# A change to a kernel

A Trainium2 kernel in Tile. Each change is traced through the code before it is run; then its result is given, and at the end why.

## The inputs

From the reference program:

~~~python
D_MODEL = 1024
BATCH = 1
SEQ = 512
DEPTH = 2
CTX_LEN = 256
GRID_W = 64
HEAD_DIM = 64
N_Q_HEADS = 8
N_KV_HEADS = 2
Q_PER_KV = N_Q_HEADS // N_KV_HEADS
ATTN_WIDTH = N_Q_HEADS * HEAD_DIM
KV_WIDTH = N_KV_HEADS * HEAD_DIM
WINDOW = 128
Q_BLOCK = 128
ROPE_BASE = 10000.0
ROPE_PAIRS_PER_AXIS = HEAD_DIM // 4
CONV_WIDTH = 256
CONV_K = 3
SSM_WIDTH = 256
SSM_GROUP = 16
SSM_GROUPS = SSM_WIDTH // SSM_GROUP
SSM_STATE = 64
MIX_WIDTH = ATTN_WIDTH + CONV_WIDTH + SSM_WIDTH
IN_WIDTH = ATTN_WIDTH + 2 * KV_WIDTH + 3 * CONV_WIDTH + SSM_WIDTH
D_FF = 4 * D_MODEL
N_MOD = 6
EPS = 1e-6
NEG_INF = -1e30
kernel_name = 'hybrid_dit_parallel_groups'
_drawn_inputs = setup_inputs
def setup_inputs(seed: int = 0) -> dict:
    key = jax.random.key(seed)
    ks = jax.random.split(key, 24)
    f32 = jnp.float32
    nrm = lambda k, shape, s: jax.random.normal(k, shape, f32) * s
    lam_im_base = jnp.pi * jnp.arange(SSM_STATE, dtype=f32)
    return {
        'x': nrm(ks[0], (BATCH, SEQ, D_MODEL), 1.0),
        'c': nrm(ks[1], (BATCH, D_MODEL), 1.0),
        'ctx': nrm(ks[2], (BATCH, CTX_LEN, D_MODEL), 1.0),
        'c_ctx': nrm(ks[3], (D_MODEL,), 1.0),
        'w_ada': nrm(ks[4], (DEPTH, D_MODEL, N_MOD * D_MODEL), 0.5 * D_MODEL ** -0.5),
        'b_ada': nrm(ks[5], (DEPTH, N_MOD * D_MODEL), 0.02),
        'norm_g': 1.0 + nrm(ks[6], (DEPTH, 4, D_MODEL), 0.02),
        'w_in': nrm(ks[7], (DEPTH, D_MODEL, IN_WIDTH), D_MODEL ** -0.5),
        'conv_w': nrm(ks[8], (DEPTH, CONV_K, CONV_WIDTH), CONV_K ** -0.5),
        'attn_sink': nrm(ks[9], (DEPTH, N_Q_HEADS), 0.5),
        'ssm_lam_re': -0.5 + nrm(ks[10], (DEPTH, 2, SSM_GROUPS, SSM_STATE), 0.01),
        'ssm_lam_im': lam_im_base + nrm(ks[11], (DEPTH, 2, SSM_GROUPS, SSM_STATE), 0.01),
        'ssm_log_dt': jax.random.uniform(ks[12], (DEPTH, 2, SSM_GROUPS), f32,
                                         minval=math.log(1e-3), maxval=math.log(1e-1)),
        'ssm_b_re': nrm(ks[13], (DEPTH, 2, SSM_GROUPS, SSM_STATE, SSM_GROUP), (2 * SSM_GROUP) ** -0.5),
        'ssm_b_im': nrm(ks[14], (DEPTH, 2, SSM_GROUPS, SSM_STATE, SSM_GROUP), (2 * SSM_GROUP) ** -0.5),
        'ssm_c_re': nrm(ks[15], (DEPTH, 2, SSM_GROUPS, SSM_GROUP, SSM_STATE), (2 * SSM_STATE) ** -0.5),
        'ssm_c_im': nrm(ks[16], (DEPTH, 2, SSM_GROUPS, SSM_GROUP, SSM_STATE), (2 * SSM_STATE) ** -0.5),
        'ssm_d': nrm(ks[17], (DEPTH, SSM_WIDTH), 1.0),
        'w_glu': nrm(ks[18], (DEPTH, SSM_WIDTH, SSM_WIDTH), SSM_WIDTH ** -0.5),
        'b_glu': nrm(ks[19], (DEPTH, SSM_WIDTH), 0.02),
        'w_out': nrm(ks[20], (DEPTH, MIX_WIDTH, D_MODEL), MIX_WIDTH ** -0.5),
        'w_mlp_in': nrm(ks[21], (DEPTH, D_MODEL, D_FF), D_MODEL ** -0.5),
        'w_mlp_out': nrm(ks[22], (DEPTH, D_FF, D_MODEL), D_FF ** -0.5),
    }
def setup_inputs(seed=0):
    import zlib
    import numpy as np
    out = dict(_drawn_inputs(seed))
    spreads = {}
    factors = {'norm_g': 2.816,
     'attn_sink': 64.0,
     'ssm_lam_re': 64.0,
     'ssm_lam_im': 34.744,
     'ssm_log_dt': 39.72,
     'ssm_b_re': 50.28,
     'ssm_b_im': 48.576,
     'ssm_c_re': 50.552,
     'ssm_c_im': 49.072,
     'b_glu': 64.0}
    for name, (base, spread) in spreads.items():
        noise = np.random.default_rng([zlib.crc32(name.encode()), seed]).standard_normal(out[name].shape)
        drawn = base * np.exp(spread * noise) if base else spread * noise
        out[name] = __import__('jax').numpy.asarray(drawn.astype(out[name].dtype))
    for name, factor in factors.items():
        out[name] = (out[name] * factor).astype(out[name].dtype)
    return out
~~~

## The kernel

This version passes the check below. Parts that the changes do not touch are left out, as marked.

~~~python
import numpy as np
from contextlib import ExitStack
import concourse.bass as bass
import concourse.tile as tile
from concourse import mybir
F32 = mybir.dt.float32
F32R = mybir.dt.float32r
BF16 = mybir.dt.bfloat16
I32 = mybir.dt.int32
AF = mybir.ActivationFunctionType
OP = mybir.AluOpType
AX = mybir.AxisListType
P = 128
D = 1024
NL = 512
NCX = 256
NT = NL + NCX
NEG = -1e30
MAGIC = 12582912.0
TS = 8
NCH = NT // TS
CCH = NCX // TS
LCH = NL // TS
def consts():
# ... lines 25 to 31 left out
    ar, ac = row[:, None] * fr, col[:, None] * fr
# ... lines 33 to 70 left out
def bc(ap, axis, n):
    return ap.unsqueeze(axis).to_broadcast(list(ap.shape[:axis]) + [n] + list(ap.shape[axis:]))
def ssm_params(E, a):
    nc, tc = E.nc, E.tc
    V, G = nc.vector, nc.gpsimd
    cst = E.cst
    E.pw = cst.tile([P, 2, 32, 9], F32, name="ssm_pw")
    E.fz = cst.tile([P, 2, 32], F32, name="ssm_fz")
    E.w8 = cst.tile([P, 2, 32], F32, name="ssm_w8")
    E.r8 = cst.tile([P, 32], F32, name="ssm_r8")
    with tc.tile_pool(name="prm", bufs=1) as pool:
        cnt = [0]
        eng = [V]
# ... lines 84 to 101 left out
        def mul(x, y, o=None):
            return tt(x, y, OP.mult, o)
        def add(x, y, o=None):
# ... lines 105 to 115 left out
        def pow2(kf):
            b = ts(kf, 127.0, OP.add)
# ... lines 118 to 122 left out
        def exp(x):
            x = ts(x, 126.0, OP.min, -126.0, OP.max)
            kf = rnd(x, 1.4426950408889634)
            r = stt(kf, -0.693359375, x, OP.mult, OP.add)
            r = stt(kf, 2.12194440e-4, r, OP.mult, OP.add)
            q = horner(r, [1 / 5040, 1 / 720, 1 / 120, 1 / 24, 1 / 6, 0.5, 1.0])
            p = ts(q, 1.0, OP.add)
            k1 = rnd(kf, 0.5)
            k2 = sub(kf, k1)
            return mul(mul(p, pow2(k1)), pow2(k2))
        def sincos(t):
            n = rnd(t, 0.6366197723675814)
            r = t
            rest = np.pi / 2
            for k in range(5):
# ... lines 138 to 140 left out
                r = stt(n, -float(part), r, OP.mult, OP.add)
            z = mul(r, r)
            q = ts(z, -1.9515295891e-4, OP.mult, 8.3321608736e-3, OP.add)
            q = mul(q, z)
            q = stt(q, -1.6666654611e-1, z, OP.add, OP.mult)
            s = stt(q, 1.0, r, OP.add, OP.mult)
            q = ts(z, 2.443315711809948e-5, OP.mult, -1.388731625493765e-3, OP.add)
            q = mul(q, z)
            q = stt(q, 4.166664568298827e-2, z, OP.add, OP.mult)
            q = stt(q, -0.5, z, OP.add, OP.mult)
            c = ts(q, 1.0, OP.add)
            ni = new(I32)
            V.tensor_copy(ni, n)
            n1 = ts(n, 1.0, OP.add)
# ... lines 155 to 163 left out
            even = ts(odd, -1.0, OP.mult, 1.0, OP.add)
            ss = ts(bit(ni, 2), -1.0, OP.mult, 1.0, OP.add)
            cs_ = ts(bit(n1i, 2), -1.0, OP.mult, 1.0, OP.add)
            so = mul(add(mul(s, even), mul(c, odd)), ss)
            co = mul(add(mul(c, even), mul(s, odd)), cs_)
            return so, co
        def cmul(ar, ai, br, bi, o_r, o_i, shape):
            t1, t2, t3, t4 = (new(shape=shape) for _ in range(4))
            mul(ar, br, t1)
            mul(ai, bi, t2)
            mul(ar, bi, t3)
            mul(ai, br, t4)
            sub(t1, t2, o_r)
            add(t3, t4, o_i)
        lp = new(shape=(P, 96))
        nc.sync.dma_start(lp, a["ssm_prm"])
        lr, li, ld = lp[:, 0:32], lp[:, 32:64], lp[:, 64:96]
# ... lines 181 to 195 stand in the diff
        pw = E.pw
        V.memset(pw[:, 0, :, 0], 1.0)
        V.memset(pw[:, 1, :, 0], 0.0)
        mul(r, cs, pw[:, 0, :, 1])
        mul(r, sn, pw[:, 1, :, 1])
        for m in (1, 2, 4):
            def bcst(ap):
                return ap if m == 1 else bc(ap, 2, m)
            src = (lambda q: pw[:, q, :, 1:1 + m]) if m > 1 else (lambda q: pw[:, q, :, 1])
# ... lines 205 to 211 stand in the diff
        mul(cr, den, E.fz[:, 0])
        mul(ci, den, E.fz[:, 1])
        r2 = mul(r, r)
        r4 = mul(r2, r2)
        mul(r4, r4, E.r8)
        ur, ui = cs, sn
        for k in range(3):
            o_r, o_i = (E.w8[:, 0], E.w8[:, 1]) if k == 2 else (new(), new())
            cmul(ur, ui, ur, ui, o_r, o_i, (P, 32))
            ur, ui = o_r, o_i
def ssm_load(E, a, l):
    nc = E.nc
    S = Env()
    S.b = E.mp.tile([P, 2, 16, 16], F32, name="ssm_b", tag="T3", bufs=2)
    S.bb = E.mp.tile([P, 2, 16, 16], F32, name="ssm_bb", tag="ssm_bb", bufs=1)
    S.c = E.mp.tile([P, 2, 2, P], F32, name="ssm_c", tag="ssm_c", bufs=1)
    nc.sync.dma_start(S.b, a["ssm_b"][l])
    nc.sync.dma_start(S.c, a["ssm_c"][l])
    nc.vector.tensor_scalar(out=S.c[:, 1], in0=S.c[:, 1], scalar1=-1.0, scalar2=None, op0=OP.mult)
    lc = slice(l * 16, l * 16 + 16)
    fr, fi = bc(E.fz[:, 0, lc], 2, 16), bc(E.fz[:, 1, lc], 2, 16)
    t1 = E.mp.tile([P, 16, 16], F32, name="ssm_t", tag="ssm_y", bufs=2)
    t2 = E.mp.tile([P, 16, 16], F32, name="ssm_t", tag="ssm_y", bufs=2)
    V = nc.vector
    V.tensor_mul(t1, S.b[:, 0], fr)
    V.tensor_mul(t2, S.b[:, 1], fi)
    V.tensor_sub(S.bb[:, 0], t1, t2)
    t1 = E.mp.tile([P, 16, 16], F32, name="ssm_t", tag="ssm_y", bufs=2)
    t2 = E.mp.tile([P, 16, 16], F32, name="ssm_t", tag="ssm_y", bufs=2)
    V.tensor_mul(t1, S.b[:, 1], fr)
    V.tensor_mul(t2, S.b[:, 0], fi)
    V.tensor_add(S.bb[:, 1], t1, t2)
    S.dd = E.mp.tile([16, 16, 16], F32, name="ssm_dd", tag="ssm_dd", bufs=1)
    dv = a["ssm_d"][l].rearrange("(o g i) -> o g i", o=1, g=16)
# ... lines 246 to 282 stand in the diff
    U = {}
    cb = E.mp.tile([P, 2, 2, 4, 2, 16], F32, name="ssm_cb", tag="ssm_cb", bufs=1)
    G.memset(cb, 0.0)
# ... lines 286 to 292 stand in the diff
        c0 = (l * 2 + d) * 8 + half * 4
        b0 = d * 8 + half * 4
        cs = slice(c0, c0 + 4)
        bs = slice(b0, b0 + 4)
        u.cs = cs
        x = E.xa([P, 2, 4, 8, 16])
# ... lines 299 to 314 stand in the diff
            pt = E.pt(E.ps)
            for k in range(4):
                nc.tensor.transpose(pt[:, k * P:(k + 1) * P], x[:, q, k].rearrange("p m j -> p (m j)"), E.ident)
            E.copy(xt[:, q].rearrange("p k c -> p (k c)"), pt)
        u.xt = xt
    for d in range(2):
        pk = E.pt(E.ps)
        for k in range(4):
            ok = pk[:, k * 32:(k + 1) * 32]
            rr = cb[:, 0, d, k].rearrange("p g i -> p (g i)")
            ri = cb[:, 1, d, k].rearrange("p g i -> p (g i)")
# ... lines 326 to 330 left out
            if d == 0:
                yy = U[1].x
                rr = cb[:, 0, 1, k].rearrange("p g i -> p (g i)")
                ri = cb[:, 1, 1, k].rearrange("p g i -> p (g i)")
# ... lines 335 to 338 left out
        ks = E.mp.tile([P, 8, 16], F32, name="ssm_k", tag="ssm_k", bufs=1)
        E.copy(ks.rearrange("p g i -> p (g i)"), pk[:, :P])
        st = E.strips[l]
        if d == 0:
            V.tensor_add(ks[:16], ks[:16], S.dd[:, half * 8:half * 8 + 8])
            E.bdma(st[7:15, :, half].rearrange("m j c -> (m j) c"), ks.rearrange("p g i -> p (g i)"))
        else:
            E.bdma(st[0:7, :, half].rearrange("m j c -> (m j) c"), ks[:112].rearrange("p g i -> p (g i)"))
    return U
def ssm_tm(E, l, half):
    tr = E.mp.tile([P, 8, 8, 16], F32, name="ssm_tr", tag="A4", bufs=E.na4)
    tm = E.mp.tile([P, 8, 8, 16], F32, name="ssm_tm", tag="ssm_tm", bufs=1)
    st = E.strips[l]
    E.bdma(tr.rearrange("p t g i -> p t (g i)"),
           bass.AP(tensor=st.tensor, offset=st.offset + half * P, ap=[[256, P], [4096, 8], [1, P]]))
    E.copy(tm, tr.rearrange("p t g i -> p g t i"))
# ... lines 355 to 361 stand in the diff
    yield
    for half in range(2):
        U = ssm_mats(E, S, 1, half)
        for d in range(2):
            E.bdma(E.sp_x[half, d], U[d].xt.rearrange("p q k c -> p (q k c)"))
        yield
        for d in range(2):
            ssm_out_mat(E, S, U[d], half, d)
# ... lines 370 to 379 stand in the diff
    for d in range(2):
        u = U[d] = Env()
        c0 = (2 + d) * 8 + half * 4
        u.cs = slice(c0, c0 + 4)
        u.xt = E.mp.tile([P, 2, 4, P], F32, name="ssm_xt", tag="B4", bufs=E.nb4)
        E.bdma(u.xt.rearrange("p q k c -> p (q k c)"), E.sp_x[half, d])
    for d in range(2):
        U[d].o = E.mp.tile([P, 2, 4, 8, 16], F32, name="ssm_o", tag="B4", bufs=E.nb4)
        E.bdma(U[d].o.rearrange("p q k t i -> p (q k t i)"), E.sp_o[half, d])
    return U
def ssm_out_mat(E, S, u, half, d):
    nc = E.nc
    V, G = nc.vector, nc.gpsimd
    cs = u.cs
    sl = slice(1, 9) if d == 0 else slice(8, 0, -1)
    pr, pi = bc(E.pw[:, 0, cs, sl], 3, 16), bc(E.pw[:, 1, cs, sl], 3, 16)
    pn = slice(half * 64, half * 64 + 64)
    cr = bc(S.c[:, 0, d, pn].rearrange("p (a i) -> p a i", i=16), 2, 8)
    ci = bc(S.c[:, 1, d, pn].rearrange("p (a i) -> p a i", i=16), 2, 8)
    o = E.mp.tile([P, 2, 4, 8, 16], F32, name="ssm_o", tag="B4", bufs=E.nb4)
# ... lines 400 to 409 stand in the diff
    nc = E.nc
    V, G = nc.vector, nc.gpsimd
    sp = {}
    for d in range(2):
        u = U[d]
        c0 = 0 if d == 0 else CCH
        pd = [E.pt(E.ps) for _ in range(2)]
        for q in range(2):
            for k in range(4):
                for g in range(2):
                    nc.tensor.matmul(pd[q][g * 64:g * 64 + 64, k * NCH:(k + 1) * NCH],
                                     u.xt[:, q, k, g * 64:g * 64 + 64],
                                     u_t[:, half * 8 + 2 * k + g, c0:c0 + NCH], start=True, stop=True)
# ... lines 423 to 443 stand in the diff
        if d == 0:
            zs, off = slice(0, n), 1
            G.memset(s[:, :, :, 0:1], 0.0)
# ... lines 447 to 460 stand in the diff
    return sp
def ssm_read(E, U, tm, sp, u_t, half, y_d, lat_only):
    nc = E.nc
    V = nc.vector
    lo = CCH if lat_only else 0
    n = NCH - lo
    pys = [E.pt(E.ps) for _ in range(2)]
    for k in range(4):
        def out(g):
            return pys[g][:, k * n:(k + 1) * n]
        for g in range(2):
            g8 = 2 * k + g
            nc.tensor.matmul(out(g), tm[:, g8].rearrange("p t i -> p (t i)"), u_t[:, half * 8 + g8, lo:NCH], start=True, stop=False,
                             skip_group_check=True)
        for d in range(2):
            for q in range(2):
                for g in range(2):
                    rows = slice(g * 64, g * 64 + 64)
                    nc.tensor.matmul(out(g), U[d].o[rows, q, k].rearrange("p t i -> p (t i)"),
                                     sp[d][rows, q, k, lo:NCH], start=False, stop=d == 1 and q == 1,
                                     skip_group_check=True)
    for b, py in enumerate(pys):
# ... lines 483 to 491 stand in the diff
        E.bdma(y_d[:, :, g0:g0 + 7:2, lo:NCH].rearrange("t i g c -> (t i) g c"), gl)
def ssm_glu(E, pool, a, l, y_d, lat_only, put):
    nc = E.nc
    V = nc.vector
    lo = CCH if lat_only else 0
    n = NCH - lo
    wg = E.t2([P, 2, 256])
    nc.sync.dma_start(wg.rearrange("p k c -> p (k c)"), a["w_glu"][l])
    bg = E.bglu[:, 2 * l:2 * l + 2]
    for th in range(2):
        tsl = slice(th * 4, th * 4 + 4)
        yc = []
        for k in range(2):
            y = pool.tile([P, 4, NCH], F32, name="glu_y", tag="p3", bufs=E.np3)[:, :, :n]
            E.bdma(y, y_d[tsl, k * 8:(k + 1) * 8, :, lo:NCH].rearrange("t i g c -> (i g) t c"))
            yc.append(y)
        for m in range(2):
# ... lines 509 to 512 left out
            sg = pool.tile([P, 4, NCH], F32, name="glu_s", tag="p3", bufs=E.np3)[:, :, :n]
            nc.scalar.activation(sg, o, AF.Tanh, bias=bg[:, m:m + 1], scale=0.25)
            V.tensor_scalar(out=sg, in0=sg, scalar1=0.25, scalar2=0.25, op0=OP.mult, op1=OP.add)
            put(m, th, sg, yc[m], lo)
def setup(E, tc, a):
    E.tc, E.nc = tc, tc.nc
    E.copy = lambda o, i: E.nc.scalar.copy(o, i)
    E.bdma = lambda o, i: E.nc.sync.dma_start(o, i)
    E.pt = lambda tag: E.pp.tile([P, 1024 if tag == 'q' else 512], F32, name="ps_" + tag, tag=E.pb[tag][1],
                                 bufs=E.pb[tag][0])
    E.f4 = lambda shape, dt=F32: E.f4p.tile(shape, dt, name="f4", tag="f4", bufs=E.nf4)
    E.t2 = lambda shape, dt=F32: E.sm.tile(shape, dt, name="t2", tag="t2", bufs=4)
    E.g4 = lambda shape, dt=F32: E.g4p.tile(shape, dt, name="g4", tag="g4", bufs=E.ng4)
    E.p3 = lambda shape, dt=F32: E.ap.tile(shape, dt, name="p3", tag="p3", bufs=E.np3)
def rsqrt_mean(E, ss, tag="rs"):
    V = E.nc.vector
# ... lines 529 to 532 left out
        V.tensor_scalar(out=o, in0=x, scalar1=s1, scalar2=s2, op0=op0, op1=op1)
    ts(v, ss, 1.0 / D, OP.mult, 1e-6, OP.add)
    V.tensor_scalar(out=t.bitcast(I32), in0=v.bitcast(I32), scalar1=1, scalar2=None, op0=OP.logical_shift_right)
    ts(z.bitcast(I32), t.bitcast(I32), -1.0, OP.mult, float(0x5F1FFFF9), OP.add)
# ... lines 537 to 544 left out
    V.scalar_tensor_tensor(out=z, in0=t, scalar=2.38924456, in1=z, op0=OP.subtract, op1=OP.mult)
    zvz()
    ts(r, t, -0.375 * k ** 5, OP.mult, 1.25 * k ** 3, OP.add)
    V.tensor_mul(r, r, t)
    V.scalar_tensor_tensor(out=r, in0=r, scalar=1.875 * k, in1=z, op0=OP.subtract, op1=OP.mult)
    return r
def wtile(E, shape, dt=F32):
    return E.wp.tile(shape, dt, name="w", tag="w", bufs=E.nw)
def wload(E, views):
    nc = E.nc
    raws, out = [], []
    for v in views:
        raws.append(wtile(E, [P, 1024]))
        nc.sync.dma_start(raws[-1], v)
# ... lines 559 to 565 stand in the diff
    return [[x.rearrange("p (k c) -> p k c", k=k) for x in hl] for hl in wload(E, [w[b0 + i] for i in range(n)])]
def w_out_load(E, l, half):
    return [x for b in (0, 2) for x in blocks(E, E.a["w_out"][l, half], b, 2, 2)]
# ... lines 569 to 572 left out
def sq_sum(E, x, acc, dump=None):
    if dump is None:
        dump = E.sm.tile([P, 512], BF16, name="dump", tag="dump", bufs=2)[:, :x.shape[1]]
    E.nc.scalar.activation(dump, x, AF.Square, accum_out=acc)
def new_ss(E):
    return E.sm.tile([P, 2, 2], F32, name="ss", tag="ss", bufs=6)
def residual(E, hs, fs, r, dst, first=None, last=False):
    nc = E.nc
    ss = E.sm.tile([P, 2], F32, name="ss2", tag="ss2", bufs=4)
    for k, (h, f) in enumerate(zip(hs, fs)):
        for x, cs in ([(f, slice(0, D))] if first is None else [(first[k], slice(0, 512)), (f[:, 512:], slice(512, D))]):
            nc.vector.scalar_tensor_tensor(out=h[:, cs], in0=x, scalar=r[:, k:k + 1], in1=h[:, cs], op0=OP.mult,
                                           op1=OP.add)
        nc.sync.dma_start(dst[k], h)
        if k and last:
            nc.vector.tensor_tensor_reduce(out=f, in0=h, in1=h, scale=1.0, scalar=0.0, op0=OP.mult, op1=OP.add,
# ... lines 589 to 592 left out
    for k, (h, f) in enumerate(zip(hs, fs)):
        if k and last:
            nc.vector.tensor_scalar(out=f, in0=h, scalar1=r[:, k:k + 1], scalar2=None, op0=OP.mult)
        else:
            nc.scalar.mul(f, h, r[:, k:k + 1])
class Cols:
# ... lines 599 to 602 left out
    def __call__(self, q, kc, ts=slice(None)):
        return self.t[q][kc // self.per][:, kc % self.per, ts]
def transpose_mod(E, xn, w, A, sh, dst, ts=slice(None), tag='m', mode=None, ks=range(8)):
# ... lines 606 to 608 left out
    for k in ks:
        pt = E.pt(tag)[:, :n]
        for i, x in enumerate(xn):
            nc.tensor.transpose(pt[:, i * P:(i + 1) * P], x[:, k * P:(k + 1) * P], E.ident)
        a_, s_ = A[:, w, k:k + 1], sh[:, w, k:k + 1]
# ... lines 614 to 628 stand in the diff
    nc = E.nc
    E.cT = E.cst.tile([P, 8, 32], F32, name="cT")
    E.vecs = E.cst.tile([P, 64], F32, name="vecs")
    E.bglu = E.cst.tile([P, 4], F32, name="bglu")
    nc.sync.dma_start(E.vecs, a["vecs"])
    t = E.sm.tile([P, 16], F32, name="c_t")
    nc.scalar.activation(t, E.vecs[:, :16], AF.Tanh, scale=0.5)
    nc.vector.tensor_scalar(out=t, in0=t, scalar1=0.5, scalar2=0.5, op0=OP.mult, op1=OP.add)
# ... lines 637 to 640 left out
def ada_layer(E, a, l):
# ... lines 642 to 645 left out
    M.gd = E.tc.dram_tile([2, 2, D], F32, name=f"gd{l}")
    return M
def ada_slice(E, a, M, l, s):
    nc = E.nc
    V = nc.vector
    for kc in range(8):
        raw = [wtile(E, [P, 1024]) for _ in range(2)]
        for k in range(2):
            c0 = s * 2048 + k * 1024
            nc.sync.dma_start(raw[k], a["w_ada"][l, kc * P:(kc + 1) * P, c0:c0 + 1024])
        if kc == 0:
            pa = E.pt('a')
        for k in range(2):
            for b in range(4):
                nc.tensor.matmul(pa[32 * b:32 * b + 32, k * 256:(k + 1) * 256], E.cT[:, kc],
                                 raw[k][:, b * 256:(b + 1) * 256], start=kc == 0 and k == 0, stop=kc == 7,
# ... lines 662 to 668 stand in the diff
    V.tensor_add(rows, rows, pa)
    pt = E.pt('a')
    for q in range(4):
        nc.tensor.transpose(pt[:, q * P:(q + 1) * P], rows[:, q * P:(q + 1) * P], E.ident)
# ... lines 673 to 675 left out
    if s != 1:
        k = 0 if s == 0 else 1
        o = 8 if s == 0 else 0
        V.scalar_tensor_tensor(out=M.A[k], in0=M.mod[s][:, :, o:o + 8], scalar=1.0, in1=bc(M.gpre[:, k], 1, 2),
                               op0=OP.add, op1=OP.mult)
    if s != 0:
        k = s - 1
        gp = E.t2([P, 512])[:, :256]
        nc.gpsimd.memset(gp, 0.0)
        for b in range(4):
            gv = a["norm_g"][l, 1 + 2 * k, b * 256:(b + 1) * 256].rearrange("(o c) -> o c", o=1)
            nc.sync.dma_start(gp[32 * b:32 * b + 2], gv.to_broadcast([2, 256]))
        V.tensor_mul(gp, gp, rows[:, k * 256:(k + 1) * 256])
        for b in range(4):
            nc.sync.dma_start(M.gd[k, :, b * 256:(b + 1) * 256], gp[32 * b:32 * b + 2])
def ada_half(E, a, M, l, h, rows):
    nc = E.nc
    V = nc.vector
# ... lines 694 to 700 stand in the diff
                             start=kc == 0, stop=kc == 7)
    rows = rows[:, h]
    V.tensor_add(rows, rows, pa[:, :256])
    pt = E.pt('a')
    for q in range(2):
        nc.tensor.transpose(pt[:, q * P:(q + 1) * P], rows[:, q * P:(q + 1) * P], E.ident)
# ... lines 707 to 710 left out
    ks = slice(h * 4, h * 4 + 4)
    V.scalar_tensor_tensor(out=M.A[0][:, :, ks], in0=mv[:, :, 1], scalar=1.0, in1=bc(M.gpre[:, 0, ks], 1, 2),
                           op0=OP.add, op1=OP.mult)
def load_gate(E, M, k, w):
    g = E.f4([P, D])
    E.nc.sync.dma_start(g, M.gd[k, w:w + 1].to_broadcast([P, D]))
    return g
def attn_q(E, kv, q):
# ... lines 719 to 725 left out
    for e in range(2):
        a_, b_ = slice(64 * e, 64 * e + 64), slice(64 - 64 * e, 128 - 64 * e)
        nc.scalar.copy(qs[a_, :, e], pv[a_])
        nc.vector.tensor_sub(qs[b_, :, e], pv[a_], qs[a_, :, e].bitcast(F32))
    return qs
def attn_scores(E, blk, kv, qs, lat, kt):
    nc = E.nc
    V = nc.vector
# ... lines 734 to 739 left out
    mx, nm, sm, es = (st[:, k] for k in range(4))
    for i in range(4):
# ... lines 742 to 744 left out
        if nl:
            rk = slice(keys[0] * P, (keys[0] + nl) * P)
# ... lines 747 to 750 left out
        V.tensor_tensor_reduce(out=p[i][:, :nk * P], in0=pq[:, l0:768],
                               in1=E.mask[:, moff:moff + nk].rearrange("p a b -> p (a b)"), scale=0.125,
                               scalar=-3e38, op0=OP.add, op1=OP.max, accum_out=mx[:, i:i + 1])
    h4 = slice(kv * 4, kv * 4 + 4)
    V.scalar_tensor_tensor(out=nm, in0=mx, scalar=-1.0, in1=E.nsink[:, h4], op0=OP.mult, op1=OP.min)
# ... lines 756 to 763 left out
        V.tensor_scalar(out=p[i][:, :nk * P], in0=p[i][:, :nk * P], scalar1=sm[:, i:i + 1], scalar2=None,
                        op0=OP.mult)
    return p, keys
def attn_values(E, kv, p, keys, v, mix):
    nc = E.nc
    V = nc.vector
    nk = len(keys)
    pts = E.ap.tile([P, 5, 512], F32, name="pts", tag="pts", bufs=1)
    for j in range(nk):
# ... lines 773 to 775 left out
        (V.tensor_copy if j % 2 else E.copy)(pts[:, j], pt)
    po = E.pt('t')
    for j in range(nk):
        vv = v[:, keys[j], kv * 64:(kv + 1) * 64]
        pr = pts[:, j].rearrange("p (a e t) -> p a e t", a=2, e=2)
        for e in range(2):
            nc.tensor.matmul(po[e * 64:(e + 1) * 64, :256], vv, pr[:, :, e], start=j == 0, stop=j == nk - 1)
    pv = po[:, :256].rearrange("p (a t) -> p a t", a=2)
    mh, ml = mix(0), mix(1)
    nc.scalar.copy(mh, pv)
    V.tensor_sub(ml, pv, mh.bitcast(F32))
def rope(E, out, src, t, nh):
    nc = E.nc
    V = nc.vector
    C, S = E.rope[:, t, 0], E.rope[:, t, 1]
    sv = src.rearrange("p (h x) -> p h x", h=nh)
    ov = out.rearrange("p (h x) -> p h x", h=nh)
    V.tensor_mul(ov, sv, bc(C, 1, nh))
# ... lines 794 to 797 left out
    for f in range(2):
        V.tensor_mul(t4[:, :, :, f], s4[:, :, :, 1 - f], bc(S4[:, :, f], 1, nh))
    nc.gpsimd.tensor_add(out, out, tmp[:, :nh * 64])
def hybrid_kernel(tc, a, out):
    E = Env()
    setup(E, tc, a)
# ... lines 804 to 816 stand in the diff
        E.sm = ctx.enter_context(tc.tile_pool(name="sm", bufs=1))
        E.wp = ctx.enter_context(tc.tile_pool(name="wp", bufs=1))
        E.f4p = ctx.enter_context(tc.tile_pool(name="f4p", bufs=1))
        E.ident = E.cst.tile([P, P], F32, name="ident")
        nc.sync.dma_start(E.ident, a["k_ident"])
        E.strips = [tc.dram_tile([15, 16, 2, P], F32, name=f"strips{l}") for l in range(2)]
        E.a, E.out = a, out
        E.h_in = [a["x"][0, t * P:(t + 1) * P] for t in range(4)] + [a["ctx"][0, t * P:(t + 1) * P] for t in range(2)]
        hd = tc.dram_tile([3, 6, P, D], F32, name="h_d")
        E.h_d = [[E.h_in[t] for t in range(6)]] + [[hd[k, t] for t in range(6)] for k in range(3)]
        E.Ms = [None, None]
# ... lines 828 to 833 left out
    E.pb = {tag: (n, f"{i}{tag}") for i, (tag, n) in enumerate(bufs.items())}
    return E.tc.tile_pool(name="ps" + name, bufs=1, space=bass.MemoryType.PSUM, reuse_waits="tile")
def block(E, l, cols):
    tc, nc, a = E.tc, E.nc, E.a
    with psum_phase(E, f"w{l}", s=3, a=1, m=4) as E.pp, \
# ... lines 839 to 849 stand in the diff
            tc.tile_pool(name=f"prep{l}", bufs=1, reuse_waits="tile") as E.mp:
        E.ps, E.nb4 = 'a', 2
        E.xa = E.f4
# ... lines 853 to 857 left out
def startup(E):
    nc, a = E.nc, E.a
    V, G = nc.vector, nc.gpsimd
# ... lines 861 to 864 left out
    E.Ms = [ada_layer(E, a, l) for l in range(2)]
# ... lines 866 to 872 left out
    for t in (4, 5, 0, 1, 2, 3):
        if t % 2:
            nc.scalar.mul(xs[t], xs[t], r[:, t:t + 1])
        else:
# ... lines 877 to 883 stand in the diff
    for h in range(2):
        ada_half(E, a, M, 0, h, rows)
        if h:
# ... lines 887 to 890 left out
        for w in (1, 0):
            if h == 0:
                cols[w] = Cols(E, E.f4, NCX if w else NL)
# ... lines 894 to 902 stand in the diff
    for kc in ks:
        mm3(E.nc, pt, wh[:, kc], wl[:, kc], A(0, kc), A(1, kc), kc == 0, kc == 7)
def u_proj(E, l, cols, tag, order):
    nc = E.nc
    E.u_d = E.tc.dram_tile([8, 16, 16, P], F32, name=f"u_d{l}")
# ... lines 908 to 920 left out
    for part in parts:
        for sg, m, h in part:
# ... lines 923 to 927 left out
            if sg == 0:
                nc.scalar.copy(us[m][:, :, CCH:NCH], v)
            else:
                nc.scalar.copy(us[m][:, :, :CCH], v)
                nc.vector.tensor_copy(us[m][:, :, NCH:], v)
        yield
    for m in range(2):
        E.bdma(E.u_d[:, m * 8:(m + 1) * 8].rearrange("t i g c -> (i g) t c"), us[m])
def phase_w(E, l, cols):
    nc, a, tc = E.nc, E.a, E.tc
    V, G = nc.vector, nc.gpsimd
# ... lines 939 to 942 left out
    y_d = tc.dram_tile([8, 16, 16, NCH], F32, name=f"y_d{l}")
# ... lines 944 to 952 left out
        pt = E.pt('m')[:, :n]
        cols_proj(E, pt, w, m, A)
        return pt
# ... lines 956 to 966 stand in the diff
    zs, mC = {}, {}
    nsg = 2 if both else 1
    def conv(part, w):
        for m in range(2):
            if part == "cc":
                zs[m] = E.f4([P, 516 + NCX])
                G.memset(zs[m], 0.0)
            for sg in range(nsg):
# ... lines 975 to 977 left out
                z = zs[m]
                if part == "cc":
                    nc.scalar.copy(z[:, o + 1:o + n + 1], pt)
                elif part == "cx":
                    V.tensor_mul(z[:, o + 1:o + n + 1], z[:, o + 1:o + n + 1], pt)
# ... lines 983 to 989 stand in the diff
                else:
                    if sg == 0:
                        mC[m] = [E.f4([P, NT], F32R) for _ in range(2)]
                    cs = slice(NL if sg else 0, (NL if sg else 0) + n)
# ... lines 994 to 1013 stand in the diff
        U1 = ssm_fill(E, 1)
        s1 = ssm_scan(E, S, U1, u_t, l, 1, not both)
        conv("cc", wcc)
        ssm_read(E, U0, t0, s0, u_t, 0, y_d, not both)
    t1 = ssm_tm(E, l, 1)
# ... lines 1019 to 1021 left out
    ssm_read(E, U1, t1, s1, u_t, 1, y_d, not both)
    step(sn[4])
    conv("cb", wcb)
    st = Env()
    st.mC, st.y_d = mC, y_d
    return st
def phase_a(E, l, cols, st):
    nc, a = E.nc, E.a
    V, G = nc.vector, nc.gpsimd
# ... lines 1031 to 1033 left out
    E.mask = E.ap.tile([P, 9, P], F32, name="mask")
    E.rope = E.ap.tile([P, 4, 2, 64], F32, name="ropet")
    nc.sync.dma_start(E.mask, a["k_mask"])
    nc.sync.dma_start(E.rope, a["k_rope"])
    E.nsink = E.sm.tile([P, 8], F32, name="nsink", tag="nsink", bufs=1)
    sv = a["attn_sink"][l].rearrange("(o c) -> o c", o=1)
    nc.sync.dma_start(E.nsink, sv.to_broadcast([P, 8]))
    V.tensor_scalar(out=E.nsink, in0=E.nsink, scalar1=-1.0, scalar2=None, op0=OP.mult)
# ... lines 1042 to 1044 left out
    def rows_proj(t, ws, n):
# ... lines 1046 to 1048 left out
        for wh, wl in ws:
            for k in range(wh.shape[1]):
                js = slice(j * P, (j + 1) * P)
# ... lines 1052 to 1054 left out
    for grp in ((4, 5), (0, 1, 2, 3)):
        ks = []
        for t in grp:
            pt = rows_proj(t, wkv, 256)
            nc.scalar.copy(vt[:, t], pt[:, P:])
            k = E.p3([P, 2, 2, 64])
            if t < 4:
                kr = E.p3([P, P])
                rope(E, kr, pt[:, :P], t, 2)
                G.tensor_copy(k, bc(kr.rearrange("p (h x) -> p h x", h=2), 2, 2))
            else:
                V.tensor_copy(k, bc(pt[:, :P].rearrange("p (h x) -> p h x", h=2), 2, 2))
            ks.append(k)
        for kv in range(2):
            pt = E.pt('t')
            n = len(grp) * P
            for i, k in enumerate(ks):
                nc.tensor.transpose(pt[:, i * P:(i + 1) * P], k[:, kv].rearrange("p e x -> p (e x)"), E.ident)
            ts = slice(0, NL) if len(grp) == 4 else slice(NL, NT)
            nc.scalar.copy(kt[0][:, kv, ts], pt[:, :n])
# ... lines 1075 to 1092 left out
        for c0, c1, cs in (((CCH, NCH, slice(0, NL)), (0, CCH, slice(NL, NT))) if both else ((0, LCH, slice(0, NL)),)):
# ... lines 1094 to 1155 left out
    V, G = nc.vector, nc.gpsimd
# ... lines 1157 to 1195 left out
def phase_mlp(E, l, cols):
    nc, a = E.nc, E.a
    V, G = nc.vector, nc.gpsimd
# ... lines 1199 to 1211 left out
    def mlp1(h1, c, w, sg, part=None):
# ... lines 1213 to 1220 left out
        V.scalar_tensor_tensor(out=s, in0=pt, scalar=0.0, in1=s, op0=OP.max, op1=OP.mult)
        hi, lo = (h1[sg][q](c)[:, ts] for q in range(2))
# ... lines 1223 to 1232 left out
    for g in range(8):
# ... lines 1234 to 1262 left out
        for t in order:
# ... lines 1264 to 1279 left out
            for hf in range(2):
                cs = slice(hf * 512, (hf + 1) * 512)
# ... lines 1282 to 1302 left out
            elif l == 1 and t:
                ks = slice(0, 2) if t == 1 else slice(t % 2, t % 2 + 1)
# ... lines 1305 to 1309 left out
                for q, h, r in late:
                    for hf in range(2):
                        cs = slice(hf * 512, (hf + 1) * 512)
# ... lines 1313 to 1331 left out
~~~

## The check

Each version is built for the chip and then run in the instruction-level simulator with its race detector on. The run must end, and the outputs must be finite and agree with the reference within bounds. A version can fail by a data race, a semaphore race, a deadlock, NaN or inf, wrong values, a read of memory that it has not written, or a refusal by the build. The simulator fills memory that was never written with NaN and refuses most reads of bytes that still belong to an earlier tile. Tile gives a tile its slot at its first write; tiles of one tag take their slots in the order in which the code first writes them, while other ready work may be reordered; a deadlock over slots is found when the kernel is built.

## Change 1, to the kernel above

~~~diff
--- before.py
+++ after.py
@@ -181,15 +181,11 @@
         mx = tt(stt(lr, -1.0, lr, OP.mult, OP.max), stt(li, -1.0, li, OP.mult, OP.max), OP.max)
         rn = new()
         V.reciprocal(rn, mx)
-        eng[0] = G
         ar, ai = mul(lr, rn), mul(li, rn)
         den = add(mul(ar, ar), mul(ai, ai))
-        eng[0] = V
         V.reciprocal(den, den)
-        eng[0] = G
         den = mul(den, rn)
         nai = ts(ai, -1.0, OP.mult)
-        eng[0] = V
         dt = exp(ld)
         r = exp(mul(lr, dt))
         sn, cs = sincos(mul(li, dt))
@@ -205,7 +201,6 @@
             dst = (lambda q: pw[:, q, :, m + 1:2 * m + 1]) if m > 1 else (lambda q: pw[:, q, :, 2])
             cmul(src(0), src(1), bcst(pw[:, 0, :, m]), bcst(pw[:, 1, :, m]), dst(0), dst(1),
                  (P, 32) if m == 1 else (P, 32, m))
-        eng[0] = G
         nre = ts(pw[:, 0, :, 1], 1.0, OP.subtract)
         cr, ci = new(), new()
         cmul(nre, pw[:, 1, :, 1], ar, nai, cr, ci, (P, 32))
@@ -246,37 +241,25 @@
     nc.sync.dma_start(S.dd, dv.to_broadcast([16, 16, 16]))
     V.tensor_mul(S.dd, S.dd, bc(E.ident[:16, :16], 1, 16))
     return S
-def ssm_table(E, l, d, a0, na, tab):
+def ssm_table(E, c0, n, tab):
     nc = E.nc
     V, G = nc.vector, nc.gpsimd
-    c0 = (l * 2 + d) * 8 + a0
-    cs = slice(c0, c0 + na)
-    tb = tab if d == 0 else tab[:, :, :, ::-1]
-    G.memset(tb[:, 0, :, 0:1], 1.0)
-    G.memset(tb[:, 1, :, 0:1], 0.0)
-    wr, wi = E.w8[:, 0, cs], E.w8[:, 1, cs]
+    cs = slice(c0, c0 + n)
+    G.memset(tab[:, 0, :, 0:1], 1.0)
+    G.memset(tab[:, 1, :, 0:1], 0.0)
+    V.tensor_copy(tab[:, :, :, 1], E.w8[:, :, cs])
     m = 1
-    while m < NCH:
-        n = min(m, NCH - m)
-        wrb, wib = bc(wr, 2, n), bc(wi, 2, n)
-        t1 = E.mp.tile([P, 8, 32], F32, name="ssm_tt", tag="ssm_y", bufs=2)[:, :na, :n]
-        t2 = E.mp.tile([P, 8, 32], F32, name="ssm_tt", tag="ssm_y", bufs=2)[:, :na, :n]
-        ar, ai = tb[:, 0, :, 0:n], tb[:, 1, :, 0:n]
-        o_r, o_i = tb[:, 0, :, m:m + n], tb[:, 1, :, m:m + n]
-        V.tensor_mul(o_r, ar, wrb)
-        G.tensor_mul(t1, ai, wib)
-        V.tensor_sub(o_r, o_r, t1)
-        G.tensor_mul(o_i, ar, wib)
-        G.tensor_mul(t2, ai, wrb)
-        V.tensor_add(o_i, o_i, t2)
-        m *= 2
-        if m < NCH:
-            nw = E.mp.tile([P, 4, 8], F32, name="ssm_w", tag="ssm_w", bufs=2)[:, :, :na]
-            V.tensor_mul(nw[:, 2], wr, wr)
-            V.tensor_mul(nw[:, 3], wi, wi)
-            V.tensor_sub(nw[:, 0], nw[:, 2], nw[:, 3])
-            V.scalar_tensor_tensor(out=nw[:, 1], in0=wr, scalar=2.0, in1=wi, op0=OP.mult, op1=OP.mult)
-            wr, wi = nw[:, 0], nw[:, 1]
+    while m < NCH - 1:
+        k = min(m, 24, NCH - 1 - m)
+        t = E.mp.tile([P, 2, n, 24], F32, name="ssm_tt", tag="T3", bufs=2)[:, :, :, :k]
+        a, o = tab[:, :, :, 1:1 + k], tab[:, :, :, m + 1:m + 1 + k]
+        br, bi = (bc(tab[:, q, :, m], 2, k) for q in range(2))
+        for q in range(2):
+            V.tensor_mul(o[:, q], a[:, q], br)
+            V.tensor_mul(t[:, q], a[:, 1 - q], bi)
+        V.tensor_sub(o[:, 0], o[:, 0], t[:, 0])
+        V.tensor_add(o[:, 1], o[:, 1], t[:, 1])
+        m += k
 def ssm_mats(E, S, l, half):
     nc = E.nc
     V, G = nc.vector, nc.gpsimd
@@ -286,7 +269,7 @@
     for g in range(2):
         sl = slice(g * 64, g * 64 + 64)
         for q in range(2):
-            G.tensor_copy(cb[sl, q, :, :, g], S.c[sl, q, :, half * 64:half * 64 + 64].rearrange(
+            nc.scalar.copy(cb[sl, q, :, :, g], S.c[sl, q, :, half * 64:half * 64 + 64].rearrange(
                 "p d (a i) -> p d a i", i=16))
     for d in range(2):
         u = U[d] = Env()
@@ -299,16 +282,14 @@
         sl = slice(0, 8) if d == 0 else slice(7, None, -1)
         pr, pi = bc(E.pw[:, 0, cs, sl], 3, 16), bc(E.pw[:, 1, cs, sl], 3, 16)
         br, bi = bc(S.bb[:, 0, bs], 2, 8), bc(S.bb[:, 1, bs], 2, 8)
-        def cm(o_r, o_i, xr, xi, yr, yi, neg):
-            t = E.mp.tile([P, 4, 8, 16], F32, name="ssm_m", tag="T3", bufs=2)
-            V.tensor_mul(o_r, xr, yr)
-            G.tensor_mul(t, xi, yi)
-            V.tensor_sub(o_r, o_r, t)
-            t = E.mp.tile([P, 4, 8, 16], F32, name="ssm_m", tag="T3", bufs=2)
-            G.tensor_mul(o_i, xr, yi)
-            G.tensor_mul(t, xi, yr)
-            V.tensor_add(o_i, o_i, t) if not neg else V.tensor_sub(o_i, t, o_i)
-        cm(x[:, 0], x[:, 1], pr, pi, br, bi, False)
+        t = E.mp.tile([P, 4, 8, 16], F32, name="ssm_m", tag="T3", bufs=2)
+        V.tensor_mul(x[:, 0], pr, br)
+        V.tensor_mul(t, pi, bi)
+        V.tensor_sub(x[:, 0], x[:, 0], t)
+        t = E.mp.tile([P, 4, 8, 16], F32, name="ssm_m", tag="T3", bufs=2)
+        V.tensor_mul(x[:, 1], pr, bi)
+        V.tensor_mul(t, pi, br)
+        V.tensor_add(x[:, 1], x[:, 1], t)
         u.x = x
         xt = E.mp.tile([P, 2, 4, P], F32, name="ssm_xt", tag="B4", bufs=E.nb4)
         for q in range(2):
@@ -355,7 +336,7 @@
     return tm
 def ssm_spill(E):
     nc = E.nc
-    E.sp_t = E.tc.dram_tile([2, P, 2, 8, NCH], F32, name="sp_t")
+    E.sp_t = E.tc.dram_tile([P, 2, 16, NCH], F32, name="sp_t")
     E.sp_x = E.tc.dram_tile([2, 2, P, 1024], F32, name="sp_x")
     E.sp_o = E.tc.dram_tile([2, 2, P, 1024], F32, name="sp_o")
     S = ssm_load(E, E.a, 1)
@@ -370,10 +351,10 @@
             E.bdma(E.sp_o[half, d], U[d].o.rearrange("p q k t i -> p (q k t i)"))
         yield
         for d in range(2):
-            a0 = half * 4
+            c0 = d * 8 + half * 4
             tab = E.mp.tile([P, 2, 4, NCH], F32, name="ssm_tab", tag="B4", bufs=E.nb4)
-            ssm_table(E, 1, d, a0, 4, tab)
-            E.bdma(E.sp_t[d, :, :, a0:a0 + 4], tab)
+            ssm_table(E, 16 + c0, 4, tab)
+            E.bdma(E.sp_t[:, :, c0:c0 + 4], tab)
         yield
 def ssm_fill(E, half):
     U = {}
@@ -400,10 +381,10 @@
     t1 = E.mp.tile([P, 4, 8, 16], F32, name="ssm_m", tag="T3", bufs=2)
     t2 = E.mp.tile([P, 4, 8, 16], F32, name="ssm_m", tag="T3", bufs=2)
     V.tensor_mul(o[:, 0], pr, cr)
-    G.tensor_mul(t1, pi, ci)
+    V.tensor_mul(t1, pi, ci)
     V.tensor_add(o[:, 0], o[:, 0], t1)
-    G.tensor_mul(o[:, 1], pr, ci)
-    G.tensor_mul(t2, pi, cr)
+    V.tensor_mul(o[:, 1], pr, ci)
+    V.tensor_mul(t2, pi, cr)
     V.tensor_sub(o[:, 1], o[:, 1], t2)
     u.o = o
 def ssm_scan(E, S, U, u_t, l, half, lat_only):
@@ -423,21 +404,23 @@
         dr, di = (pd[q][:, :4 * NCH].rearrange("p (k c) -> p k c", k=4) for q in range(2))
         z = E.mp.tile([P, 2, 4, NCH], F32, name="ssm_z", tag="ssm_z", bufs=2)
         t = E.mp.tile([P, 2, 4, NCH], F32, name="ssm_zt", tag="T3", bufs=2)
-        tc_, ts_ = (S.tab[d][:, q, half * 4:half * 4 + 4] for q in range(2))
+        ks = slice(d * 8 + half * 4, d * 8 + half * 4 + 4)
+        rv = slice(None) if d == 0 else slice(None, None, -1)
+        tc_, ts_ = (S.tab[:, q, ks, rv] for q in range(2))
         V.tensor_mul(z[:, 0], dr, tc_)
         V.tensor_mul(t[:, 0], di, ts_)
         V.tensor_mul(z[:, 1], di, tc_)
         V.tensor_mul(t[:, 1], dr, ts_)
-        G.tensor_add(z[:, 0], z[:, 0], t[:, 0])
-        G.tensor_sub(z[:, 1], z[:, 1], t[:, 1])
-        zo = E.mp.tile([P, 2, 4, NCH], F32, name="ssm_zo", tag="ssm_z", bufs=2)
+        V.tensor_add(z[:, 0], z[:, 0], t[:, 0])
+        V.tensor_sub(z[:, 1], z[:, 1], t[:, 1])
+        rz = E.mp.tile([P, 4, NCH], F32, name="ssm_rz", tag="T3", bufs=2)
+        V.tensor_copy(rz, bc(E.r8[:, u.cs], 2, NCH))
+        e = 0 if d == 0 else NCH - 1
+        G.memset(rz[:, :, e:e + 1], 0.0)
+        rf = rz.rearrange("p k c -> p (k c)")[:, rv]
         for q in range(2):
-            for k in range(4):
-                r8 = E.r8[:, u.cs.start + k:u.cs.start + k + 1].to_broadcast([P, NCH])
-                i, o = z[:, q, k], zo[:, q, k]
-                if d == 1:
-                    i, o = i[:, ::-1], o[:, ::-1]
-                V.tensor_tensor_scan(o, r8, i, 0.0, OP.mult, OP.add)
+            zq = z[:, q].rearrange("p k c -> p (k c)")[:, rv]
+            V.tensor_tensor_scan(zq, rf, zq, 0.0, OP.mult, OP.add)
         s = E.mp.tile([P, 2, 4, NCH + CCH], F32, name="ssm_s", tag="A4", bufs=E.na4)
         t = E.mp.tile([P, 2, 4, NCH], F32, name="ssm_zt", tag="T3", bufs=2)
         n = NCH - 1
@@ -447,14 +430,13 @@
         else:
             zs, off = slice(1, NCH), CCH
             G.memset(s[:, :, :, CCH + n:CCH + n + 1], 0.0)
-        V.tensor_mul(s[:, 0, :, off:off + n], zo[:, 0, :, zs], tc_[:, :, zs])
-        G.tensor_mul(t[:, 0, :, :n], zo[:, 1, :, zs], ts_[:, :, zs])
-        V.tensor_mul(s[:, 1, :, off:off + n], zo[:, 0, :, zs], ts_[:, :, zs])
-        G.tensor_mul(t[:, 1, :, :n], zo[:, 1, :, zs], tc_[:, :, zs])
-        V.tensor_sub(s[:, 0, :, off:off + n], s[:, 0, :, off:off + n], t[:, 0, :, :n])
-        G.tensor_add(s[:, 1, :, off:off + n], s[:, 1, :, off:off + n], t[:, 1, :, :n])
+        so, tn = s[:, :, :, off:off + n], t[:, :, :, :n]
+        V.tensor_mul(so, z[:, :, :, zs], bc(tc_[:, :, zs], 1, 2))
+        V.tensor_mul(tn, z[:, :, :, zs], bc(ts_[:, :, zs], 1, 2))
+        V.tensor_sub(so[:, 0], so[:, 0], tn[:, 1])
+        V.tensor_add(so[:, 1], so[:, 1], tn[:, 0])
         if d == 1 and not lat_only:
-            G.tensor_copy(s[:, :, :, 0:CCH], s[:, :, :, NCH:NCH + CCH])
+            nc.scalar.copy(s[:, :, :, 0:CCH], s[:, :, :, NCH:NCH + CCH])
         sp[d] = s
         if l == 0:
             ssm_out_mat(E, S, u, half, d)
@@ -483,9 +465,8 @@
         py = py[:, :4 * n].rearrange("p (g c) -> p g c", g=4)
         y2 = E.mp.tile([P, 4, NCH], F32, name="ssm_y2", tag="ssm_y", bufs=2)[:, :, :n]
         gl = E.mp.tile([P, 4, NCH], F32, name="ssm_gl", tag="ssm_y", bufs=2)[:, :, :n]
-        nc.scalar.activation(y2, py, AF.Square)
-        V.tensor_scalar(out=y2, in0=y2, scalar1=0.044715, scalar2=1.0, op0=OP.mult, op1=OP.add)
-        V.tensor_mul(y2, y2, py)
+        nc.scalar.activation(y2, py, AF.Square, scale=0.21145921591594)
+        V.scalar_tensor_tensor(out=y2, in0=y2, scalar=1.0, in1=py, op0=OP.add, op1=OP.mult)
         nc.scalar.activation(y2, y2, AF.Tanh, scale=0.7978845608028654)
         V.scalar_tensor_tensor(out=gl, in0=y2, scalar=1.0, in1=py, op0=OP.add, op1=OP.mult)
         g0 = half * 8 + b
@@ -559,7 +540,7 @@
     for turn, raw in enumerate(raws):
         hi, lo = (wtile(E, [P, 1024], F32R) for _ in range(2))
         nc.scalar.copy(hi, raw)
-        (nc.gpsimd if turn % 2 else nc.vector).tensor_sub(lo, raw, hi.bitcast(F32))
+        (nc.gpsimd if turn % 2 and E.wpool else nc.vector).tensor_sub(lo, raw, hi.bitcast(F32))
         out.append((hi, lo))
     return out
 def blocks(E, w, b0, n, k):
@@ -614,15 +595,15 @@
         hi, lo = dst(0, k, ts), dst(1, k, ts)
         full = E.t2([P, 512])[:, :n]
         p = mode[k]
-        if p in "op":
+        if p in "ope":
             nc.scalar.activation(hi, pt, AF.Identity, bias=s_, scale=a_)
-        if p == "a":
+        if p in "ae":
             nc.scalar.activation(full, pt, AF.Identity, bias=s_, scale=a_)
         else:
             nc.vector.tensor_scalar(out=full, in0=pt, scalar1=a_, scalar2=s_, op0=OP.mult, op1=OP.add)
         if p == "a":
             nc.vector.tensor_copy(hi, full)
-        elif p not in "op":
+        elif p not in "ope":
             nc.scalar.copy(hi, full)
         (nc.gpsimd if p in "pab" else nc.vector).tensor_sub(lo, full, hi.bitcast(F32))
 def ada_init(E, a):
@@ -662,7 +643,7 @@
                                  skip_group_check=True)
         yield
     rows = E.t2([P, 512])
-    V.memset(rows, 0.0)
+    nc.gpsimd.memset(rows, 0.0)
     bias = a["b_ada"][l, s * 2048:(s + 1) * 2048].rearrange("(o k b j) -> b o k j", o=1, k=2, b=4)
     for b in range(4):
         nc.sync.dma_start(rows[32 * b:32 * b + 2].rearrange("p (k j) -> p k j", k=2), bias[b].to_broadcast([2, 2, 256]))
@@ -694,7 +675,7 @@
     w = a["w_ada"][l].rearrange("r (s c) -> r s c", c=D)
     pa = E.pt('a')
     for kc in range(8):
-        raw = wtile(E, [P, 2, 512])
+        raw = E.mp.tile([P, 2, 512], F32, name="ada_w", tag="B4", bufs=E.nb4) if h else wtile(E, [P, 2, 512])
         nc.sync.dma_start(raw, w[kc * P:(kc + 1) * P, 0:2, h * 512:(h + 1) * 512])
         for b in range(4):
             nc.tensor.matmul(pa[32 * b:32 * b + 32, :256], E.cT[:, kc], raw[:, b // 2, b % 2 * 256:][:, :256],
@@ -804,13 +785,13 @@
     nc = E.nc
     V, G = nc.vector, nc.gpsimd
     E.nw, E.nf4, E.ng4, E.np3 = 10, 19, 12, 8
-    E.smode = "oppooppo"
+    E.smode = "eoeoeoeo"
     E.pmode = "abababab"
     E.mmode = "adadadad"
     E.nqs, E.ps = 3, 's'
     E.vlag, E.vfirst, E.plag, E.qa = 1, True, (3, 3), (6, 4)
     E.nada, E.ada1 = 2, {4: 4, 5: 4, 6: 4, 7: 4}
-    E.steps = ((2, 2, 2, 5, 6), (1, 1, 1, 3, 4))
+    E.steps = ((0, 2, 2, 5, 8), (1, 1, 1, 3, 4))
     E.npr = {1: 3, 2: 2, 3: 2}
     with ExitStack() as ctx:
         E.cst = ctx.enter_context(tc.tile_pool(name="cst", bufs=1))
@@ -839,11 +820,13 @@
             tc.tile_pool(name=f"ssm{l}", bufs=1, reuse_waits="tile") as E.mp:
         E.ps, E.na4, E.nb4 = 's', 3 + l, 4
         E.xa = lambda shape: E.mp.tile(shape, F32, name="ssm_x", tag="A4", bufs=E.na4)
+        E.wpool = False
         if l == 0:
             cols = startup(E)
         st = phase_w(E, l, cols)
     with psum_phase(E, f"a{l}", m=2, t=2, q=2) as E.pp, \
             tc.tile_pool(name=f"att{l}", bufs=1, reuse_waits="tile") as E.ap:
+        E.wpool = True
         phase_a(E, l, cols, st)
     with psum_phase(E, f"m{l}", m=3, a=1, q=2) as E.pp, \
             tc.tile_pool(name=f"mlp{l}", bufs=1, reuse_waits="tile") as E.g4p, \
@@ -877,7 +860,7 @@
             V.tensor_scalar(out=xs[t], in0=xs[t], scalar1=r[:, t:t + 1], scalar2=None, op0=OP.mult)
     cols = [None, None]
     rows = E.f4([P, 2, 256])
-    V.memset(rows, 0.0)
+    G.memset(rows, 0.0)
     for b in range(4):
         bv = a["b_ada"][0, b // 2 * D:(b // 2 + 1) * D].rearrange("(o h j c) -> j o h c", o=1, h=2, j=2)[b % 2]
         nc.sync.dma_start(rows[32 * b:32 * b + 2], bv.to_broadcast([2, 2, 256]))
@@ -894,9 +877,10 @@
             transpose_mod(E, [xs[t] for t in ((4, 5) if w else range(4))], w, M.A[0], M.mod[0][:, :, 0:8], cols[w], tag='s',
                           mode=E.smode, ks=range(h * 4, h * 4 + 4))
     drain(E.up)
-    E.S = ssm_load(E, a, 0)
+    S = E.S = ssm_load(E, a, 0)
+    S.tab = E.mp.tile([P, 2, 16, NCH], F32, name="ssm_tab")
+    ssm_table(E, 0, 16, S.tab)
     E.U0 = ssm_mats(E, E.S, 0, 0), ssm_tm(E, 0, 0)
-    E.U1 = ssm_mats(E, E.S, 0, 1)
     return cols
 def cols_proj(E, pt, w, m, A, ks=range(8)):
     wh, wl = w[m]
@@ -956,11 +940,10 @@
     cw = E.vecs[:, 48 + 6 * l:54 + 6 * l].rearrange("p (j m) -> p j m", j=3)
     u_t = E.mp.tile([P, 16, P], F32, name="u_t")
     S = E.S if l == 0 else Env()
-    S.tab = [E.mp.tile([P, 2, 8, NCH], F32, name=f"ssm_tab{d}") for d in range(2)]
     if l == 1:
+        S.tab = E.mp.tile([P, 2, 16, NCH], F32, name="ssm_tab")
         U0, t0 = ssm_fill(E, 0), ssm_tm(E, 1, 0)
-        for d in range(2):
-            E.bdma(S.tab[d], E.sp_t[d])
+        E.bdma(S.tab, E.sp_t)
     else:
         U0, t0 = E.U0
     E.bdma(u_t, E.u_d.rearrange("t i g c -> (t i) g c"))
@@ -983,7 +966,7 @@
                     if sg == 0:
                         zs["y", m] = E.f4([P, NT])
                     y = zs["y", m][:, (NL if sg else 0):][:, :n]
-                    V.tensor_scalar(out=y, in0=z[:, o:o + n], scalar1=cw[:, 0, m:m + 1], scalar2=None, op0=OP.mult)
+                    nc.scalar.mul(y, z[:, o:o + n], cw[:, 0, m:m + 1])
                     for j in (1, 2):
                         V.scalar_tensor_tensor(out=y, in0=z[:, o + j:o + j + n], scalar=cw[:, j, m:m + 1], in1=y,
                                                op0=OP.mult, op1=OP.add)
@@ -994,20 +977,17 @@
                     y = zs["y", m][:, cs]
                     V.tensor_mul(y, y, pt)
                     nc.scalar.copy(mC[m][0][:, cs], y)
-                    G.tensor_sub(mC[m][1][:, cs], y, mC[m][0][:, cs].bitcast(F32))
+                    V.tensor_sub(mC[m][1][:, cs], y, mC[m][0][:, cs].bitcast(F32))
     sn = E.steps[l]
     step(sn[0])
     wcc = blocks(E, wc, 2, 2, 8)
     step(sn[1])
     wcx = blocks(E, wc, 4, 2, 8)
     step(sn[2])
-    if l == 0:
-        for d in range(2):
-            ssm_table(E, 0, d, 0, 8, S.tab[d])
     s0 = ssm_scan(E, S, U0, u_t, l, 0, not both)
     if both:
-        U1 = E.U1
         ssm_read(E, U0, t0, s0, u_t, 0, y_d, not both)
+        U1 = ssm_mats(E, S, 0, 1)
         conv("cc", wcc)
         s1 = ssm_scan(E, S, U1, u_t, l, 1, not both)
     else:
~~~

### Trace

**Step 1. The diff by hunk.**
- `ssm_params`: the `eng[0] = G` switches go.
- `ssm_table(E, c0, n, tab)`: a new power table, forward for both directions, scratch in tag T3.
- `ssm_mats`: `cb` copies move to ScalarE and products to VectorE, tag T3.
- `ssm_spill`: `sp_t` becomes `[P, 2, 16, NCH]`.
- `ssm_out_mat`: products move to VectorE.
- `ssm_scan`: reversed table reads, one in-place scan over 384 columns with a reset array `rz`, and a merged rotation.
- `ssm_read`: the 0.044715 goes into the Square scale.
- `wload`: gated by `E.wpool`. `transpose_mod`: mode `e`.
- `ada_half`: for h=1, `raw` in tag B4. Two memsets move to GpSimd. `E.steps[0]` changes.
- `startup`: the table is built there; `E.U1` is gone and U1 is built in `phase_w`. Conv: engine moves.

**Step 2. Parameters.** With no switch, `eng[0]` stays V throughout, and every operand is a VectorE-legal SBUF tile. The values are unchanged.

**Step 3. Table recurrence.** NT=768, so NCH=96 and CCH=32. Column 0 is (1, 0) and column 1 is `E.w8`. The loop gives (m,k): (1,1), (2,2), (4,4), (8,8), (16,16), (32,24), (56,24), (80,15), then m=95 and it stops. At m=1 column 2 is column 1 times column 1. At m=32 columns 33..56 come from columns 1..24 times column 32, all written. At m=80, `o` is columns 81..95, inside the tile. For q=0 the products are ar·br and ai·bi; for q=1 they are ai·br and ar·bi. The subtract and add then form a complex product. No column is left unwritten.

**Step 4. Does the scratch fit T3?** For n=16 it is 2·16·24·4 = 3072 bytes, equal to `ssm_zt` at 2·4·96·4 = 3072. The other T3 tile alive near it is `S.b`, last read by the `V.tensor_mul` lines of `ssm_load`, which precede. `ssm_tab` takes 12288 bytes against two former tiles of 6144, so there is no growth.

**Step 5. Table indices.** In layer 0, `ssm_table(E, 0, 16, S.tab)` uses w8 columns 0..15, with column d·8+a. The scan reads `ks = slice(d * 8 + half * 4, ...)`, the same order. In layer 1, `ssm_table(E, 16 + c0, 4, tab)` matches the old `(l * 2 + d) * 8 + a0`. Four stores cover columns 0..15 of `sp_t` before `E.bdma(S.tab, E.sp_t)`. The spill reads whole written tiles.

**Step 6. Reversal.** The old d=1 table held power 95−c at column c through `tab[:, :, :, ::-1]`. Now `S.tab[:, q, ks, rv]` gives that on reading. Can a reversed view be sliced again by `zs`? The removed code sliced `tb` the same way, `tb[:, 0, :, 0:n]`, and `pr` is another reversed operand in VectorE multiplies. Columns 1..95 of the view are powers 94..0, as before.

**Step 7. The joined scan.** `rz` is r8 broadcast, with zero at c=0 for d=0 and at c=95 for d=1. The flat order for d=0 is k=0, c=0..95, then k=1. At each c=0 the state is 0·old + z, a fresh start. For d=1 the flat view runs from k=3, c=95 down to k=0, c=0; each k is entered at c=95, where the zero sits. Would 0·inf spoil it? r8 is an eighth power of exp(lr·dt). `ssm_log_dt` times 39.72 is at most about −91, so dt is minute and r8 is about 1; sums over 96 stay finite. `rz` is written by the copy and then the memset, both before the scan, and Tile orders them.

**Step 8. Scan in place.** Output and second input are the identical access pattern `zq`, so each element is written only at the position already read. The overlap hazard the Trainium skill describes for two-port modes concerns shifted, single-source operands; here nothing is shifted and there are two tensor inputs.

**Step 9. Rotation.** `so` = z·tc for both parts and `tn` = z·ts. Then part 0 is z0·tc − z1·ts and part 1 is z1·tc + z0·ts, the old formulas. Shapes are [P,2,4,95], three free dims, as many as the `[P,4,8,16]` broadcasts already use. For d=1, `off`=32 covers columns 32..126, and the memset covers 127. The copy to 0..31 reads 96..127, all written.

**Step 10. T3, A4 and B4 order.** In each d, T3 goes t, `rz`, t. The first t ends at the two adds and `rz` ends at the scans, so each third request has a freed slot. For A4 in layer 0 with 3 slots: the two `us` tiles of `u_proj`, x0, x1, tr, s0, s1, then new x0, x1, s, s, tr. s0 and s1 end with `ssm_read`, which is written before `ssm_mats(E, S, 0, 1)`; the wait points backward. B4 with 4 slots: eight `ada_w` of 4096 bytes, each freed by its matmuls, then xt, xt, o, o. New xt slots are freed by the first scan's matmuls. No cycle forms.

**Step 11. U1's later inputs.** `S.c`, `S.bb` and `S.dd` have tags of their own, allocated once in this pool, so they are alive. `ssm_cb` has one buffer, free after the first half's matmuls. The second half's strips are written in `ssm_mats` and read by `t1 = ssm_tm(E, l, 1)` later.

**Step 12. Gelu.** 0.21145921591594² = 0.044715. `(y2 + 1) * py` has one PSUM input. Equal to the old value.

**Step 13. Modes and wload.** For `e`, ScalarE writes `hi` and `full`, and VectorE subtracts. For `o`, VectorE writes `full`. Modes a, b and d take their former branches. `E.wpool = False` precedes `startup(E)`; becoming True in phase A restores the old split. Whether the omitted lines call `wload` earlier cannot be seen.

**Step 14. Steps, memsets, conv.** 0+2+2+5+8 = 17 and 2+2+2+5+6 = 17. `step` itself is left out. The memsets precede the DMA into the same `rows`, tracked. `nc.scalar.mul` with a per-partition scale is the form used in `residual`. The `cb` copy on ScalarE starts at partitions 0 or 64 in both operands.

**Step 15. Weighing.** No fault was found. The riskiest new access is the reversed, joined in-place scan, closed by `G.memset(rz[:, :, e:e + 1], 0.0)` with e matching the direction. The later U1 build is closed by its position after `ssm_read`. The forecast is that the version passes, with a small remainder for the unseen `step` lines.

Verdict before the run: it passes the check (chance of passing: 88 in 100).

### Result

The version passed the check.

## Why change 1 passed

A near version deadlocked:

~~~text
DeadlockException: Deadlock detected!
Tile nsink_9766 (needed by I-9767, InstDMACopy from kernel.py::1020) is waiting for a slot of tag 'nsink' (without tag= or offset=, a tile's tag is its name) of pool 'sm' (bufs=1); all of that tag's slots are held by nsink_2028.
Tile ssm_x_1200 (needed by I-1202, InstTensorTensor from kernel.py::286) is waiting for a slot of tag 'A4' of pool 'ssm0' (bufs=3); all of that tag's slots are held by ssm_s_1108, ssm_s_1155, ssm_x_1178.
[cut]
~~~

From that version to this one:

~~~diff
--- before.py
+++ after.py
@@ -987,6 +987,6 @@
     s0 = ssm_scan(E, S, U0, u_t, l, 0, not both)
     if both:
+        ssm_read(E, U0, t0, s0, u_t, 0, y_d, not both)
         U1 = ssm_mats(E, S, 0, 1)
-        ssm_read(E, U0, t0, s0, u_t, 0, y_d, not both)
         conv("cc", wcc)
         s1 = ssm_scan(E, S, U1, u_t, l, 1, not both)
~~~

The change moves `U1 = ssm_mats(E, S, 0, 1)` from `startup` to behind the first scan, so its two `ssm_x` tiles now compete with that scan's two `ssm_s` tiles for tag `A4`, which has 3 slots in layer 0 (`E.na4` is `3 + l`).

Both `ssm_x` tiles must be alive together: the `d == 0` branch of `ssm_mats` takes `yy = U[1].x`. The two `ssm_s` tiles stay alive until `ssm_read` takes them as `sp[d]`. Four live tiles do not fit in three slots.

The line that keeps it right is `ssm_read(E, U0, t0, s0, u_t, 0, y_d, not both)`, written before `ssm_mats`. The near version has those two lines exchanged, and its message shows the outcome: `ssm_x_1200` waits for `A4` while `ssm_s_1108`, `ssm_s_1155` and `ssm_x_1178` hold it.

Why the later-written `ssm_read` could not run ahead is likely its PSUM tiles: they use the same `E.pt(E.ps)` tag as the tiles of `ssm_mats`, and one tag is first written in code order. The message is cut and does not name that link. The `nsink` wait is likely a follow-on.

The deciding rule, one tag's slots taken in code order and held until the last reader, comes from Tile's stated behaviour and the message.

On a chip. No chip run of this version is shown, and a pass in the simulator leaves that open.

The trace in hindsight. Step 10 decided it: with 3 `A4` slots it listed x0, x1, tr, s0, s1, then the new x0, x1, and named `ssm_read` standing before `ssm_mats(E, S, 0, 1)` as what frees the slots. It did not say that `yy = U[1].x` keeps both `ssm_x` tiles alive, nor examine the PSUM tag; the near version shows the stated order is necessary.

Step 10's "the first t ends at the two adds" is false: one is `V.tensor_add`, the other `V.tensor_sub`. The lifetime is unaffected. The same step's "In each d, T3 goes t, `rz`, t" is incomplete for layer 0, where `ssm_out_mat` takes two more `T3` tiles, `t1` and `t2`, in each d; every request still finds a slot that earlier-written lines free.

The recounted figures hold: 3072, 12288, 17, columns 32..126 and the eight table trips.

Steps 13 and 14 rested partly on left-out `step` and `wload` lines. The pass settles those for the simulator, along with the joined in-place scan.

To carry over. When a tile-building call is moved between a producer and its reader, count the live tiles of the shared tag at that point and check that the reader that frees slots is written before the call that needs them, or can run ahead of it.
